# Key factor and key decay of the HGRN heads moved into the log domain, with the Pool, DVE, ACT and PE hand-offs rearranged to match

A Trainium2 kernel in raw Bass, reviewed for correctness before it was run.

## The reference

~~~python
import jax, jax.numpy as jnp
from jax import lax
import numpy as np
D_MODEL = 1024
BATCH = 1
SEQ = 256
DEPTH = 1
DEC_BATCH = 1
DEC_SEQ = 64
PAST_LEN = 128
CHUNK = 64
A_HEADS = 8
A_DK = 128
A_DV = 128
D_A = A_HEADS * A_DK
D_B = D_MODEL // 2
CONV_K = 31
N_EXPERTS = 16
N_GROUPS = 4
EXP_PER_GROUP = N_EXPERTS // N_GROUPS
TOP_K = 2
D_FF = D_MODEL
MASK_SCORE = -1.0e4
N_IN = 4 * D_A + 2 * D_B + 2 * D_MODEL
SPLITS = [D_A, 2 * D_A, 3 * D_A, 4 * D_A, 4 * D_A + D_B, 4 * D_A + 2 * D_B,
          4 * D_A + 2 * D_B + D_MODEL]
DN_ALPHA = (2 * DEPTH) ** 0.25
DN_BETA = (8 * DEPTH) ** -0.25
LN_EPS = 1e-5
kernel_name = "hgrn2_conformer_gated_moe_stream_step"
def layer_norm(x, g, b):
    xf = x.astype(jnp.float32)
    mu = jnp.mean(xf, -1, keepdims=True)
    var = jnp.mean(jnp.square(xf - mu), -1, keepdims=True)
    return ((xf - mu) * lax.rsqrt(var + LN_EPS) * g + b).astype(x.dtype)
def rms_norm(x, g):
    xf = x.astype(jnp.float32)
    return xf * lax.rsqrt(jnp.mean(xf * xf, -1, keepdims=True) + LN_EPS) * g
def hgrn_lower_bounds(lb_logits):
    p = jax.nn.softmax(lb_logits.astype(jnp.float32), axis=0)
    return jnp.cumsum(p, axis=0) - p[0]
def gla_block(S, q, k, v, logf):
    L = q.shape[2]
    b = jnp.cumsum(logf, axis=2)
    causal = jnp.tril(jnp.ones((L, L), dtype=jnp.float32))[None, None, :, :, None]
    diff = b[:, :, :, None, :] - b[:, :, None, :, :]
    decay = jnp.exp(jnp.minimum(diff, 0.0)) * causal
    attn = jnp.einsum('bhtd,bhsd,bhtsd->bhts', q, k, decay)
    o = (jnp.einsum('bhts,bhsv->bhtv', attn, v)
         + jnp.einsum('bhtd,bhdv->bhtv', q * jnp.exp(b), S))
    b_last = b[:, :, -1:, :]
    k_dec = k * jnp.exp(b_last - b)
    S_new = (jnp.exp(b_last[:, :, 0, :])[..., None] * S
             + jnp.einsum('bhsd,bhsv->bhdv', k_dec, v))
    return S_new, o
def hgrn_scan(S0, q, k, v, logf):
    B, H, T, _ = q.shape
    n = T // CHUNK
    def to_blocks(a):
        return a.reshape(B, H, n, CHUNK, a.shape[-1]).transpose(2, 0, 1, 3, 4)
    def step(S, blk):
        return gla_block(S, *blk)
    S, o = lax.scan(step, S0, (to_blocks(q), to_blocks(k), to_blocks(v), to_blocks(logf)))
    o = o.transpose(1, 2, 0, 3, 4).reshape(B, H, T, -1)
    return S, o
def token_mixer(h, hg_state, conv_hist, lb, blocked, w_in, hg_norm_g, w_o_a,
                conv_w, conv_b, cn_g, cn_b, w_o_b, w_out):
    B, T, _ = h.shape
    f32 = jnp.float32
    proj = jnp.einsum('btd,dn->btn', h, w_in)
    q, f_pre, i_v, g_o, u_a, u_b, gate_a, gate_b = jnp.split(proj, SPLITS, axis=-1)
    zf = f_pre.astype(f32)
    lb = lb.astype(f32)
    logf = jax.nn.log_sigmoid(zf) + jnp.log1p(lb * jnp.exp(-zf))
    k = (1.0 - lb) * jax.nn.sigmoid(-zf)
    def heads(a):
        return a.astype(f32).reshape(B, T, A_HEADS, -1).transpose(0, 2, 1, 3)
    qh = heads(q) * (A_DK ** -0.5)
    kh, vh, lfh = heads(k), heads(i_v), heads(logf)
    S0 = hg_state.astype(f32)
    if blocked:
        S_new, o = hgrn_scan(S0, qh, kh, vh, lfh)
    else:
        S_new, o = gla_block(S0, qh, kh, vh, lfh)
    o = rms_norm(o, hg_norm_g).transpose(0, 2, 1, 3).reshape(B, T, D_A).astype(h.dtype)
    o = o * jax.nn.silu(g_o)
    y_a = jnp.einsum('btc,cd->btd', o, w_o_a)
    u = u_a * jax.nn.sigmoid(u_b)
    u_full = jnp.concatenate([conv_hist.astype(u.dtype), u], axis=1)
    c = lax.conv_general_dilated(
        u_full, conv_w[:, None, :].astype(u.dtype), window_strides=(1,), padding='VALID',
        dimension_numbers=('NWC', 'WIO', 'NWC'), feature_group_count=D_B) + conv_b
    c = jax.nn.silu(layer_norm(c, cn_g, cn_b))
    y_b = jnp.einsum('btc,cd->btd', c, w_o_b)
    new_conv = u_full[:, -(CONV_K - 1):, :]
    m = jax.nn.sigmoid(gate_a) * y_a + jax.nn.sigmoid(gate_b) * y_b
    out = jnp.einsum('btd,de->bte', m, w_out)
    return out, S_new, new_conv
def moe(h, w_router, router_bias, w_gate, w_up, w_down):
    B, T, _ = h.shape
    f32 = jnp.float32
    logits = jnp.einsum('btd,de->bte', h, w_router).astype(f32)
    scores = jax.nn.softmax(logits, axis=-1)
    sel = scores + router_bias.astype(f32)
    sel_g = sel.reshape(B, T, N_GROUPS, EXP_PER_GROUP)
    group_score = lax.top_k(sel_g, TOP_K)[0].sum(-1)
    g_idx = jnp.argmax(group_score, axis=-1)
    group_mask = jax.nn.one_hot(g_idx, N_GROUPS, dtype=jnp.bool_)[..., None]
    masked = jnp.where(group_mask, sel_g, MASK_SCORE).reshape(B, T, N_EXPERTS)
    _, e_idx = lax.top_k(masked, TOP_K)
    w_sel = jnp.take_along_axis(scores, e_idx, axis=-1)
    w_sel = w_sel / jnp.sum(w_sel, -1, keepdims=True)
    gates = jnp.sum(jax.nn.one_hot(e_idx, N_EXPERTS, dtype=f32) * w_sel[..., None], axis=-2)
    gates = gates.astype(h.dtype)
    y = jnp.zeros_like(h)
    for e in range(N_EXPERTS):
        a = jnp.einsum('btd,df->btf', h, w_gate[e])
        u = jnp.einsum('btd,df->btf', h, w_up[e])
        y = y + gates[..., e:e + 1] * jnp.einsum('btf,fd->btd', jax.nn.silu(a) * u, w_down[e])
    return y
def trunk(x, hg_state, conv_state, blocked, p):
    (ln_in_g, ln_in_b, w_in, lb_logits, hg_norm_g, w_o_a, conv_w, conv_b, cn_g, cn_b,
     w_o_b, w_out, ln1_g, ln1_b, w_router, router_bias, w_gate_e, w_up_e, w_down_e,
     ln2_g, ln2_b) = p
    lbs = hgrn_lower_bounds(lb_logits)
    x = layer_norm(x, ln_in_g, ln_in_b)
    new_hg, new_conv = [], []
    for l in range(DEPTH):
        mix, S_l, c_l = token_mixer(x, hg_state[l], conv_state[l], lbs[l], blocked,
                                    w_in[l], hg_norm_g[l], w_o_a[l], conv_w[l], conv_b[l],
                                    cn_g[l], cn_b[l], w_o_b[l], w_out[l])
        x = layer_norm(DN_ALPHA * x + mix, ln1_g[l], ln1_b[l])
        ff = moe(x, w_router, router_bias, w_gate_e[l], w_up_e[l], w_down_e[l])
        x = layer_norm(DN_ALPHA * x + ff, ln2_g[l], ln2_b[l])
        new_hg.append(S_l.astype(x.dtype))
        new_conv.append(c_l.astype(x.dtype))
    return x, jnp.stack(new_hg), jnp.stack(new_conv)
def setup_inputs(seed: int = 0) -> dict:
    key = jax.random.key(seed)
    ks = jax.random.split(key, 32)
    n = lambda i, s: jax.random.normal(ks[i], s, jnp.float32)
    return {
        "x_prompt": n(0, (BATCH, SEQ, D_MODEL)),
        "x_sample": n(1, (DEC_BATCH, DEC_SEQ, D_MODEL)),
        "state_hgrn": 0.3 * n(2, (DEPTH, DEC_BATCH, A_HEADS, A_DK, A_DV)),
        "state_conv": 0.5 * n(3, (DEPTH, DEC_BATCH, CONV_K - 1, D_B)),
        "ln_in_g": 1.0 + 0.05 * n(4, (D_MODEL,)),
        "ln_in_b": 0.05 * n(5, (D_MODEL,)),
        "w_in": n(6, (DEPTH, D_MODEL, N_IN)) * D_MODEL ** -0.5,
        "lb_logits": 0.5 * n(7, (DEPTH, D_A)),
        "hg_norm_g": 1.0 + 0.05 * n(8, (DEPTH, A_DV)),
        "w_o_a": n(9, (DEPTH, D_A, D_MODEL)) * (D_A ** -0.5 * DN_BETA),
        "conv_w": n(10, (DEPTH, CONV_K, D_B)) * CONV_K ** -0.5,
        "conv_b": 0.02 * n(11, (DEPTH, D_B)),
        "cn_g": 1.0 + 0.05 * n(12, (DEPTH, D_B)),
        "cn_b": 0.05 * n(13, (DEPTH, D_B)),
        "w_o_b": n(14, (DEPTH, D_B, D_MODEL)) * (D_B ** -0.5 * DN_BETA),
        "w_out": n(15, (DEPTH, D_MODEL, D_MODEL)) * (D_MODEL ** -0.5 * DN_BETA),
        "ln1_g": 1.0 + 0.05 * n(16, (DEPTH, D_MODEL)),
        "ln1_b": 0.05 * n(17, (DEPTH, D_MODEL)),
        "w_router": n(18, (D_MODEL, N_EXPERTS)) * D_MODEL ** -0.5,
        "router_bias": 0.01 * n(19, (N_EXPERTS,)),
        "w_gate_e": n(20, (DEPTH, N_EXPERTS, D_MODEL, D_FF)) * D_MODEL ** -0.5,
        "w_up_e": n(21, (DEPTH, N_EXPERTS, D_MODEL, D_FF)) * D_MODEL ** -0.5,
        "w_down_e": n(22, (DEPTH, N_EXPERTS, D_FF, D_MODEL)) * (D_FF ** -0.5 * DN_BETA),
        "ln2_g": 1.0 + 0.05 * n(23, (DEPTH, D_MODEL)),
        "ln2_b": 0.05 * n(24, (DEPTH, D_MODEL)),
    }
def reference(x_prompt, x_sample, state_hgrn, state_conv, ln_in_g, ln_in_b, w_in, lb_logits,
              hg_norm_g, w_o_a, conv_w, conv_b, cn_g, cn_b, w_o_b, w_out, ln1_g, ln1_b,
              w_router, router_bias, w_gate_e, w_up_e, w_down_e, ln2_g, ln2_b):
    p = (ln_in_g, ln_in_b, w_in, lb_logits, hg_norm_g, w_o_a, conv_w, conv_b, cn_g, cn_b,
         w_o_b, w_out, ln1_g, ln1_b, w_router, router_bias, w_gate_e, w_up_e, w_down_e,
         ln2_g, ln2_b)
    bp = x_prompt.shape[0]
    hg0 = jnp.zeros((DEPTH, bp, A_HEADS, A_DK, A_DV), x_prompt.dtype)
    cv0 = jnp.zeros((DEPTH, bp, CONV_K - 1, D_B), x_prompt.dtype)
    y_prompt, hg_prompt, conv_prompt = trunk(x_prompt, hg0, cv0, True, p)
    y_sample, hg_sample, conv_sample = trunk(x_sample, state_hgrn, state_conv, False, p)
    return (y_prompt, y_sample, hg_prompt, conv_prompt, hg_sample, conv_sample)
_drawn_inputs = setup_inputs
def setup_inputs(seed=0):
    import zlib
    import numpy as np
    out = dict(_drawn_inputs(seed))
    spreads = {}
    factors = {'state_hgrn': 6.875, 'hg_norm_g': 4.051, 'conv_b': 4.279, 'cn_g': 4.054, 'cn_b': 3.331}
    for name, (base, spread) in spreads.items():
        noise = np.random.default_rng([zlib.crc32(name.encode()), seed]).standard_normal(out[name].shape)
        drawn = base * np.exp(spread * noise) if base else spread * noise
        out[name] = __import__('jax').numpy.asarray(drawn.astype(out[name].dtype))
    for name, factor in factors.items():
        out[name] = (out[name] * factor).astype(out[name].dtype)
    return out
~~~

## The kernel before

This version passed the check below.

Parts that the change does not touch are left out, as marked.

~~~python
from contextlib import ExitStack
import concourse.bass as bass
from concourse import mybir
F32 = mybir.dt.float32
F32R = mybir.dt.float32r
BF16 = mybir.dt.bfloat16
I32 = mybir.dt.int32
ALU = mybir.AluOpType
ACT = mybir.ActivationFunctionType
AX_X = mybir.AxisListType.X
P = 128
D = 1024
KT = D // P
SEQ, DEC = 256, 64
T = SEQ + DEC
HEADS = 8
DB = 512
CT = DB // P
TAPS = 31
HALO = TAPS - 1
UW = HALO + SEQ + HALO + DEC
CW = UW - HALO
NE = 16
GR = 4
CAP = 64
PAIRS = NE // 2
ROUNDS = T // CAP
RING = 4
SLOTS = 8
EXTRA = (3, 11, 23)
FILL = [2, 7, 3, 6, 0, 4, 1, 5, 8]
RING_ONLY = 4
PARTS = 12
EPS = 1e-5
ALPHA = 2.0 ** 0.25
QSCALE = float(P) ** -0.5
MASK_SCORE = -1.0e4
TILES = [(0, 128), (128, 128), (256, 64)]
LV = [64, 32, 16, 8, 4, 2, 1]
BLK = 64
LW = 7 * BLK
LEVEL_BANKS = [4, 5, 2]
NG = 12
XO = [0] + [256 + i * T for i in range(6)]
XW = 256 + 6 * T
COFF = {"ident": 0, "reset": 128, "tri": 128 + T, "i64": 256 + T, "i16": 320 + T, "i4": 336 + T}
CWID = 340 + T
PV, PH, PG, PB, PARAMS = 0, CT * 64, CT * 64 + 9, CT * 64 + 17, CT * 64 + 25
# ... lines 49 to 64 left out
X_COPIES = ("T1", "T3", "L0", "L1", "T6", "L2", "L3", "L4", "L5", "L6", "L7")
ORDER = [2, 0, 1]
X1_BANKS = [6, 7, 4, 5, 0, 1]
LOGIT_BANKS = [6, 7, 4]
U_BANKS = [(0, 1), (2, 3), (5, 7), (1, 3)]
GATE_BANKS = [4, 6, 7, 3]
OA_BANKS = [0, 1, 2, 5]
OB_BANKS = [3, 4, 0, 1]
class Chain:
    def __init__(self, eng, sem, per=0):
        self.eng, self.sem, self.per, self.base, self.n = eng, sem, per, 0, 0
    def turn(self, i):
        self.base, self.n = (i * self.per if self.per else 0), 0
    def __call__(self, ins):
        self.n += 1
        ins.then_inc(self.sem, 1)
        self.eng.wait_ge(self.sem, self.base + self.n)
    def end(self):
        assert self.n == self.per, (self.n, self.per)
def signal(eng, ins, sem, value):
    ins.then_inc(sem, 1)
    eng.wait_ge(sem, value)
def build(nc, a, o):
    with ExitStack() as ctx:
        def sb(name, shape, dt=F32):
            return ctx.enter_context(nc.sbuf_tensor(name, shape, dt))
        def sem(name):
            return ctx.enter_context(nc.semaphore(name))
        with ExitStack() as early:
            x_at, w_at = 8 * D, 16 * D
            split_t, split_x, _, split_w = (early.enter_context(nc.sbuf_tensor(name, [P, n], F32R)) for name, n in (
# ... lines 96 to 98 left out
        QN = D // 4
# ... lines 100 to 124 left out
        AR = 15824
        OUT_AT = 9024
        with ExitStack() as early:
            mix_r = early.enter_context(nc.sbuf_tensor("mix_r", [P, 2 * KT * T], F32R))
            _, out_hi, _, one_r, out_lo = (early.enter_context(nc.sbuf_tensor(name, [P, n], F32R)) for name, n in (
                ("mix_gap", OUT_AT - 2 * KT * T), ("out_hi", D), ("pick_gap", 768), ("one_r", 384), ("out_lo", D)))
        ar = sb("ar", [P, AR])
        ps = ctx.enter_context(nc.psum_tensor("ps", [P, 8, 512], F32))
        def carve(first, *sizes):
            out, at = [], first
            for n in sizes:
# ... lines 136 to 141 left out
        tri = cst[:, COFF["tri"]:COFF["tri"] + P]
        i64 = cst[:, COFF["i64"]:COFF["i64"] + CAP]
        i16 = cst[:, COFF["i16"]:COFF["i16"] + NE]
        i4 = cst[:, COFF["i4"]:COFF["i4"] + GR]
        x0f, _, maskf = carve(0, 3 * D, 2 * D + DB + P, LW)
        x0 = x0f.rearrange("p (t n) -> p t n", t=3)
        ucf, sgu_f, acc, alI = carve(9100, CT * UW, 2 * T, CW, P)
        uc = ucf.rearrange("p (b n) -> p b n", b=CT)
        sgu = sgu_f.rearrange("p (b n) -> p b n", b=2)
        (hq, hk, hV, he, hw, hls, hb, heb, hqeb, hkde, hkT, hAM, hAS, hSA, hosq, hrs, hebl, _, hSst, hSo) = carve(
            0, 2 * T, 2 * T, 384, T, T, T, T, T, T, T, 384, 3 * LW, 384, P, T, T, 4, 892, 2 * P, 2 * P)
        two = lambda v: v.rearrange("p (b n) -> p b n", b=2)
        hq, hk, hSst, hSo, hebl = two(hq), two(hk), two(hSst), two(hSo), two(hebl)
        hV, hkT, hAS, hAM = (v.rearrange("p (b n) -> p b n", b=3) for v in (hV, hkT, hAS, hAM))
        X = [ring[:, 0, b].rearrange("p k n -> p (k n)")[:, 0:XW] for b in range(2)]
        mTf, sgbf, _, t12f, cnf, csq = carve(0, KT * T, KT * T, 2 * T, 2 * T, CT * T, CT * CW)
        gb1f = carve(7680, 2 * D)[0]
        ncv = carve(OUT_AT, 2 * DB)[0]
        crs = acc
        csum = carve(10624, CW)[0]
        mT = mTf.rearrange("p (k n) -> p k n", k=KT)
        sgb = sgbf.rearrange("p (k n) -> p k n", k=KT)
        sgl = carve(2 * KT * T, KT * T)[0].rearrange("p (k n) -> p k n", k=KT)
        t12 = t12f.rearrange("p (b n) -> p b n", b=2)
        cn = cnf.rearrange("p (c n) -> p c n", c=CT)
        csq = csq.rearrange("p (c n) -> p c n", c=CT)
        ncv = ncv.rearrange("p (s n) -> p s n", s=2)
        moved, wrt, rb = carve(10760, 512, KT * NE, NE)
        gb1 = gb1f.rearrange("p (g n) -> p g n", g=2)
        gb_in = carve(2 * KT * T, 2 * D)[0].rearrange("p (g n) -> p g n", g=2)
# ... lines 172 to 181 left out
        APART = 3 * D + 512
# ... lines 183 to 192 left out
        rt = rt.rearrange("p (w t n) -> p w t n", w=3, t=3)
        cur = [v.rearrange("p (w t e) -> p w t e", w=2, t=3) for v in (cur0, cur1)]
        flag = cnti[:, 0:1].bitcast(I32)
        stats4 = carve(4 * D + KT * NE + NE + 3 * NE, 72)[0].rearrange("p (t c s) -> p t c s", t=3, c=4)
        const_in, ident_in, params_in = (sem(n) for n in ("const_in", "ident_in", "params_in"))
        wf_in, wq_in = sem("wf_in"), sem("wq_in")
# ... lines 199 to 202 left out
        u_done, sgu_ready, u_ready, conv_done, conv_step = (sem(n) for n in ("u_done", "sgu_ready", "u_ready", "conv_done", "conv_step"))
        xh_ready, xl_ready, whi_ready, wlo_ready, uhi_ready, ulo_ready, thi_ready, tlo_ready = (
            sem(n) for n in ("xh_ready", "xl_ready", "whi_ready", "wlo_ready", "uhi_ready", "ulo_ready", "thi_ready", "tlo_ready"))
        wg_in = [sem(f"wg_in{b}") for b in range(2)]
        wb_in = sem("wb_in")
        yb_done, mb_ready = sem("yb_done"), sem("mb_ready")
        wh_in = [sem(f"wh_in{b}") for b in range(2)]
        st_in = [sem(f"st_in{b}") for b in range(2)]
        names = ("f_done q_done v_done ls_ready w_ready k_ready b_ready dr_ready dl_ready E_ready q_sb ac_ready "
                 "kde_ready xr_ready xk_ready a_done am_ready as_ready qeb_ready kdec_ready kT_done kT_sb s_done sa_sb o_done "
                 "osq_ready rms_done rstd_ready rstd_exp o_out so_ready so_stored hc_dve hp_dve hc_act hp_act hc_pool hp_pool fold_ready v_sb round")
        h = {n: sem(n) for n in names.split()}
        tailT_done, csum_ready = sem("tailT_done"), sem("csum_ready")
        cstat_done, cdiff_ready, csq_ready, crs_ready, cz_ready, cn_ready = (
            sem(n) for n in ("cstat_done", "cdiff_ready", "csq_ready", "crs_ready", "cz_ready", "cn_ready"))
        wt_in = [sem(f"wt_in{j}") for j in range(4)]
        t_done, sgt_ready, og_ready, oa_done, m_ready = sem("t_done"), sem("sgt_ready"), sem("og_ready"), sem("oa_done"), sem("m_ready")
        wo_in = sem("wo_in")
        norm_in, router_in = (sem(n) for n in ("norm_in", "router_in"))
        mix_done, var1, rstd1, x1_ready, x1T_done, x1T_sb = (sem(n) for n in ("mix_done", "var1", "rstd1", "x1_ready", "x1T_done", "x1T_sb"))
        wo_high, wo_low, mix_high, mix_low_ready, mix_halves = (
            sem(n) for n in ("wo_high", "wo_low", "mix_high", "mix_low_ready", "mix_halves"))
        yacc_ready = sem("yacc_ready")
# ... lines 226 to 257 left out
        SLOT, PC = 8 * D, D
# ... lines 259 to 280 left out
        XT_D = {int(c[1]): j + 1 for j, c in enumerate(X_COPIES) if c[0] == "T"}
        XL = {int(c[1]): j + 1 for j, c in enumerate(X_COPIES) if c[0] == "L"}
        XH, XT_A = {}, {}
# ... lines 284 to 291 left out
        def _(sp):
# ... lines 293 to 305 left out
            def load_state(i, b):
                sp.dma_start(hSst[:, b, :], a["state_hgrn"][0, 0, bass.ds(2 * i + b, 1)].rearrange("o p n -> (o p) n")).then_inc(st_in[b], 16)
            def load_pair(b, tiles):
                for s, c in enumerate(tiles):
# ... lines 310 to 349 left out
            with sp.Fori(1, 4) as i:
                for b in range(2):
                    sp.wait_ge(h["v_done"], 2 * i + b - 1)
                    load_head(i, b)
                    sp.wait_ge(h["so_ready"], 2 * i + b - 1)
                    sp.wait_ge(h["o_done"], 2 * i + b - 1)
                    load_state(i, b)
            for b in range(2):
# ... lines 358 to 446 left out
        def _(pe):
# ... lines 448 to 475 left out
            def cur_f(i, b, first):
                pe.wait_ge(wlo_ready, 2 * (2 * i + b) + 1)
                if not first:
                    pe.wait_ge(h["ls_ready"], 2 * i + b)
                project(0, piece(wh, 0), piece(wl, 0)).then_inc(h["f_done"], 1)
            def cur_q(i, b, first):
# ... lines 482 to 485 left out
            def value_tile(b, t):
                t0, n = TILES[t]
                for k in range(KT):
                    last = mm(ps[0:n, 3, t * P:t * P + P], xT[:, k, t0:t0 + n], sh[:, b, 3, k, :], k == 0, k == KT - 1)
                return last
            def cur_v(i, b, first, after_rms=False):
                pe.wait_ge(wh_in[b], i * 48 + (16, 48)[b])
                if not first:
                    pe.wait_ge(h["v_sb"], 2 * i + b)
                if after_rms:
                    pe.wait_ge(h["rstd_ready"], 2 * i + b - 1)
                value_tile(b, 0)
                value_tile(b, 1)
                value_tile(b, 2).then_inc(h["v_done"], 1)
            def levels(i, b, first):
                n1 = 2 * i + b
                pe.wait_ge(h["xr_ready"], n1 + 1)
                pe.wait_ge(h["xk_ready"], n1 + 1)
                if not first:
                    pe.wait_ge(h["am_ready"], 2 * n1)
                    pe.wait_ge(h["ac_ready"], n1)
                for t, (t0, n) in enumerate(TILES):
                    bank = LEVEL_BANKS[t]
                    for lv in range(1, 8):
                        for m in range(n // BLK):
                            s0 = t0 + BLK * m
                            if lv < 7:
                                lo = ro = X[b][:, XO[lv] + s0:XO[lv] + s0 + BLK]
                            else:
                                lo, ro = hk[:, b, s0:s0 + BLK], hq[:, b, s0:s0 + BLK]
                            last = mm(ps[BLK * m:BLK * m + BLK, bank, (lv - 1) * BLK:lv * BLK], lo, ro, True, True)
                    if t < 2:
                        last = mm(ps[0:BLK, bank, LW:LW + BLK], X[b][:, t0:t0 + BLK], X[b][:, t0 + BLK:t0 + 2 * BLK], True, True)
                    if t:
                        last.then_inc(h["a_done"], 1)
            def prev_kT(i, b, first):
                pe.wait_ge(h["kdec_ready"], 2 * i + b + 1)
                if not first:
                    pe.wait_ge(h["so_ready"], 2 * i + b)
                for t, (t0, n) in enumerate(TILES):
                    last = pe.transpose(ps[0:n, 7, t * P:t * P + P], hkde[:, t0:t0 + n], ident)
                last.then_inc(h["kT_done"], 1)
            def prev_states(i, b):
                n1 = 2 * i + b
                pe.wait_ge(h["kT_sb"], n1 + 1)
                pe.wait_ge(h["v_sb"], n1 + 1)
                for t, (t0, n) in enumerate(TILES):
                    last = mm(ps[:, 7, t * P:t * P + P], hkT[0:n, t, :], hV[0:n, t, :], True, True)
                last.then_inc(h["s_done"], 1)
            def prev_out(i, b, first):
                n1 = 2 * i + b
                if not first:
                    pe.wait_ge(h["o_out"], n1 + 1)
                pe.wait_ge(st_in[b], i * 16 + 16)
                pe.wait_ge(h["qeb_ready"], n1 + 1)
                pe.wait_ge(h["sa_sb"], n1 + 1)
                pe.wait_ge(h["as_ready"], 2 * n1 + 2)
                pe.wait_ge(h["ac_ready"], n1 + 1)
                mm(ps[:, 6, 0:128], hV[:, 0, :], hAS[:, 0, :], True, True)
                mm(ps[:, 6, 128:256], hSA, hqeb[:, 128:256], True, False)
                mm(ps[:, 6, 128:256], hV[:, 1, :], hAS[:, 1, :], False, True)
                mm(ps[:, 6, 256:320], hSst[:, b, :], hqeb[:, 256:320], True, False)
                mm(ps[:, 6, 256:320], hV[0:64, 2, :], hAS[0:64, 2, 0:64], False, True).then_inc(h["o_done"], 1)
            def rms(i, b, bank=3):
                n1 = 2 * i + b
                pe.wait_ge(h["q_sb" if bank == 1 else "v_sb"], n1 + 2)
                pe.wait_ge(h["osq_ready"], n1 + 1)
                mm(ps[:, bank, 0:T], ones, hosq, True, True).then_inc(h["rms_done"], 1)
            def head_turn(cur, prev, pprev, first=False, first_prev=False):
                if first:
                    first_f()
# ... lines 557 to 581 left out
            def conv_gate(c):
                pe.wait_ge(ulo_ready, 2 * c + 2)
                project(U_BANKS[c][1], u_hi[c % 2][1][1], u_lo[c % 2][1][1]).then_inc(u_done, 1)
            pe.wait_ge(h["ls_ready"], 8)
            conv_value(0)
            rms(3, 0, 1)
# ... lines 588 to 591 left out
            prev_states(3, 1)
            pe.wait_ge(h["am_ready"], 16)
            conv_value(1)
            prev_out(3, 1, False)
# ... lines 596 to 598 left out
            pe.wait_ge(h["ac_ready"], 8)
            mm(ps[:, 4, 0:T], ones, hosq, True, True).then_inc(h["rms_done"], 1)
            conv_value(2)
            pe.wait_ge(h["so_ready"], 8)
# ... lines 603 to 684 left out
            for k in range(KT):
                pe.wait_ge(mb_ready, k + 1)
                for hf in range(2):
                    mm(sides[hf], mT[:, k, SEQ:T], so_k[:, hf, k, :], k == 0, k == KT - 1).then_inc(mix_halves, 1)
                if k == 0:
                    for kk in range(4):
# ... lines 691 to 929 left out
        def _(act):
# ... lines 931 to 956 left out
            def u_high(c, q):
# ... lines 958 to 962 left out
                else:
                    act.wait_ge(h["a_done"], 14)
                signal(act, act.activation(u_hi[c % 2][q][1], su[:, c, q].rearrange("p k n -> p (k n)"), ACT.Copy), uhi_ready, 2 * c + q + 1)
            def t_high(i, b, q, first=False):
# ... lines 967 to 972 left out
            act.wait_ge(x0_mid, 1)
            signal(act, act.activation(x0[:, 0, :], x0[:, 0, :], ACT.Identity, scale=rstd3[:, 0:1], bias=shift0[:, :]), x0_mid, 2)
            rstd_of(var0, rstd0, step, 1)
            w_high(0, 0, 0, True)
# ... lines 977 to 979 left out
            for k in range(KT):
                if k in XT_D:
                    act.wait_ge(xl_ready, XT_D[k])
                    signal(act, act.activation(xhk[:, k, :], xT[:, k, :], ACT.Copy), xh_ready, XH[k])
                else:
                    act.wait_ge(x0T_done, k + 1)
                    signal(act, act.activation(xhk[:, k, :], ps[:, k, 0:T], ACT.Identity, scale=g_in[:, k:k + 1], bias=b_in[:, k:k + 1]), xh_ready, XH[k])
                    signal(act, act.activation(xT[:, k, :], ps[:, k, 0:T], ACT.Identity, scale=g_in[:, k:k + 1], bias=b_in[:, k:k + 1]), xh_ready, XT_A[k])
            act.wait_ge(setup_done, 2)
            step(act.activation(lnolb[:, :], olb[:, :], ACT.Ln))
            def forget(i, b, first):
                n = 2 * i + b
                cc.turn(n)
                act.wait_ge(h["f_done"], n + 1)
                if not (first and b == 0):
                    act.wait_ge(h["ls_ready"], n)
                cc(act.activation(he, ps[:, 0, 0:T], ACT.Abs))
                if not (first and b == 0):
                    act.wait_ge(h["b_ready"], n)
                cc(act.activation(hw, ps[:, 0, 0:T], ACT.Exp, scale=-1.0))
                cc(act.activation(he, he, ACT.Exp, scale=-1.0))
                cc(act.activation(he, he, ACT.Ln, bias=one1[:, :]))
                signal(act, act.activation(hw, hw, ACT.Ln, scale=lb[:, bass.ds(n, 1)], bias=one1[:, :]), h["w_ready"], n + 1)
            def q_copy(i, b, first):
                n = 2 * i + b
                act.wait_ge(h["q_done"], n + 1)
                if not first:
                    act.wait_ge(h["a_done"], 2 * n - 2)
                    act.wait_ge(h["qeb_ready"], n - 1)
                signal(act, act.activation(hq[:, b, :], ps[:, 1, 0:T], ACT.Copy, scale=QSCALE), h["q_sb"], n + 1)
            def key_exp(i, b):
                n = 2 * i + b
                act.wait_ge(h["ls_ready"], n + 1)
                signal(act, act.activation(hk[:, b, :], hk[:, b, :], ACT.Exp, bias=lnolb[:, bass.ds(n, 1)]), h["k_ready"], n + 1)
            def v_copy(i, b, first):
                n = 2 * i + b
                act.wait_ge(h["v_done"], n + 1)
                if not first:
                    act.wait_ge(h["o_done"], n)
                cc(act.activation(hV[:, 0:2, :], ps[:, 3, 0:256].rearrange("p (t n) -> p t n", t=2), ACT.Copy))
                signal(act, act.activation(hV[0:64, 2, :], ps[0:64, 3, 256:384], ACT.Copy), h["v_sb"], n + 1)
            def level_exp(i, b):
                n = 2 * i + b
                act.wait_ge(h["dr_ready"], n + 1)
                act.wait_ge(h["dl_ready"], n + 1)
                signal(act, act.activation(X[b], X[b], ACT.Exp), h["E_ready"], n + 1)
            def tile_exp(i, b, first):
                n = 2 * i + b
                if not first:
                    act.wait_ge(h["qeb_ready"], n)
                    act.wait_ge(h["kT_done"], n)
                cc(act.activation(heb, hb, ACT.Exp))
                for t, (t0, c) in enumerate(TILES):
                    last = act.activation(hkde[:, t0:t0 + c], hb[:, t0:t0 + c], ACT.Exp, scale=-1.0, bias=hb[:, t0 + c - 1:t0 + c])
                    signal(act, last, h["kde_ready"], 3 * n + t + 1)
            def prev_states(i, b, first):
                n = 2 * i + b
                act.wait_ge(h["kT_done"], n + 1)
                if not first:
                    act.wait_ge(h["s_done"], n)
                pc.turn(n)
                pc(act.activation(hkT[:, 0:2, :], ps[:, 7, 0:256].rearrange("p (t n) -> p t n", t=2), ACT.Copy))
                signal(act, act.activation(hkT[0:64, 2, :], ps[0:64, 7, 256:384], ACT.Copy), h["kT_sb"], n + 1)
            def prev_cross(i, b, first):
                n = 2 * i + b
                act.wait_ge(h["am_ready"], 2 * n + 1)
                if not first:
                    act.wait_ge(h["o_done"], n)
                signal(act, act.activation(hAS[0:BLK, 0:2, BLK:P], ps[0:BLK, 4:6, LW:LW + BLK], ACT.Copy), h["ac_ready"], n + 1)
            def prev_sa(i, b, first):
                n = 2 * i + b
                act.wait_ge(h["s_done"], n + 1)
                if not first:
                    act.wait_ge(h["so_ready"], n)
                    act.wait_ge(h["o_done"], n)
                signal(act, act.activation(hSA, ps[:, 7, 0:P], ACT.Copy), h["sa_sb"], n + 1)
            def prev_square(i, b, first):
                n = 2 * i + b
                act.wait_ge(h["o_done"], n + 1)
                if not first:
                    act.wait_ge(h["rms_done"], n)
                signal(act, act.activation(hosq, ps[:, 6, 0:T], ACT.Square), h["osq_ready"], n + 1)
            def store_states(i, b):
                n = 2 * i + b
                act.wait_ge(h["so_ready"], n + 1)
                for s, name in enumerate(("new_hgrn_prompt", "new_hgrn_sample")):
                    act.dma_start(o[name][0, 0, bass.ds(n, 1)].rearrange("o p n -> (o p) n"), hSo[:, s, :]).then_inc(h["so_stored"], 16)
            def pprev_rms(i, b, bank=3):
                n = 2 * i + b
# ... lines 1069 to 1071 left out
                signal(act, act.activation(hrs, hrs, ACT.Exp, scale=-0.5), h["rstd_exp"], n + 1)
            def head_turn(cur, nxt, prev, pprev, first=False, first_prev=False):
                forget(*cur, first or first_prev)
                if pprev:
# ... lines 1076 to 1269 left out
                        late_pair(PAIRS // 2 * r + i, 1)
                act.preload_act_table_set("natural_log_exp_and_others")
                for t in range(3):
                    rstd_of(var2, rstd2, step, t, 3)
        @block.gpsimd
        def _(pool):
            pool.wait_ge(wf_in, 16)
            pool.wait_ge(whi_ready, 1)
            signal(pool, pool.tensor_tensor(piece(wl, 0), sh[:, 0, 0].rearrange("p k n -> p (k n)"), piece(whF, 0), ALU.subtract), wlo_ready, 1)
            cc = Chain(pool, h["hc_pool"], 12)
            pc = Chain(pool, h["hp_pool"], 1)
            def key_decay(i, b):
                n = 2 * i + b
                cc.turn(n)
                pool.wait_ge(h["b_ready"], n + 1)
                for lv, hs in enumerate(LV):
                    w = SEQ if lv == 0 else T
                    xv = X[b][:, XO[lv]:XO[lv] + w].rearrange("p (m s) -> p m s", s=2 * hs)[:, :, 0:hs]
                    bv = hb[:, 0:w].rearrange("p (m s) -> p m s", s=2 * hs)
                    ins = pool.tensor_tensor(xv, bv[:, :, hs - 1:hs].to_broadcast([P, w // (2 * hs), hs]), bv[:, :, 0:hs], ALU.subtract)
                    if lv < 6:
                        cc(ins)
                signal(pool, ins, h["dl_ready"], n + 1)
            def key_side(i, b):
                n = 2 * i + b
                pool.wait_ge(h["E_ready"], n + 1)
                pool.wait_ge(h["k_ready"], n + 1)
                for lv, hs in enumerate(LV):
                    w = SEQ if lv == 0 else T
                    xv = X[b][:, XO[lv]:XO[lv] + w].rearrange("p (m s) -> p m s", s=2 * hs)[:, :, 0:hs]
                    kv = hk[:, b, 0:w].rearrange("p (m s) -> p m s", s=2 * hs)[:, :, 0:hs]
                    ins = pool.tensor_tensor(xv, xv, kv, ALU.mult)
                    if lv < 6:
                        cc(ins)
                signal(pool, ins, h["xk_ready"], n + 1)
                cc.end()
            def level_sums(i, b, first):
                n = 2 * i + b
                pc.turn(n)
                pool.wait_ge(h["fold_ready"], n + 1)
                if not first:
                    pool.wait_ge(h["o_done"], n)
                pc(pool.tensor_tensor(hAM[:, :, 0:2 * BLK], hAM[:, :, 0:2 * BLK], hAM[:, :, 2 * BLK:4 * BLK], ALU.add))
                signal(pool, pool.tensor_tensor(hAS[BLK:P, 0:2, BLK:P], hAM[BLK:P, 0:2, 0:BLK], hAM[BLK:P, 0:2, BLK:2 * BLK], ALU.add), h["as_ready"], 2 * n + 1)
                signal(pool, pool.tensor_tensor(hAS[0:BLK, :, 0:BLK], hAM[0:BLK, :, 0:BLK], hAM[0:BLK, :, BLK:2 * BLK], ALU.add), h["as_ready"], 2 * n + 2)
                pc.end()
            def head_turn(cur, prev, first_prev=False):
                if cur:
                    key_decay(*cur)
                if prev:
                    level_sums(*prev, first_prev)
                if cur:
                    key_side(*cur)
            head_turn((0, 0), None)
            head_turn((0, 1), (0, 0), True)
            with pool.Fori(1, 4) as i:
                head_turn((i, 0), (i - 1, 1))
                head_turn((i, 1), (i, 0))
            head_turn(None, (3, 1))
            pool.wait_ge(tlo_ready, 2 * NG)
            for c in range(1, CT):
                pool.wait_ge(conv_done, c + 1)
                ins = pool.tensor_tensor(csum, cT[:, 0, :] if c == 1 else csum, cT[:, c, :], ALU.add)
                if c < CT - 1:
                    signal(pool, ins, h["hc_pool"], 12 * HEADS + c)
            ins.then_inc(csum_ready, 1)
        @block.vector
        def _(dve):
            step = Chain(dve, dve_step)
            step(dve.memset(one1[:, :], 1.0))
            step(dve.memset(eps1[:, :], EPS))
# ... lines 1341 to 1388 left out
            def u_low(c, q):
                dve.wait_ge(uhi_ready, 2 * c + q + 1)
                signal(dve, dve.tensor_tensor(u_lo[c % 2][q][1], su[:, c, q].rearrange("p k n -> p (k n)"), u_hi[c % 2][q][0], ALU.subtract), ulo_ready, 2 * c + q + 1)
            dve.wait_ge(wlo_ready, 1)
            dve.wait_ge(wq_in, 16)
            w_low(0, 0, 1)
            dve.wait_ge(const_in, 32)
            step(dve.tensor_copy(mask, maskf))
            step(dve.memset(hAS[BLK:P, 0:2, 0:BLK], 0.0))
            step(dve.memset(hAM[BLK:P, 2, :], 0.0))
            signal(dve, dve.memset(hrs, 0.0), h["o_out"], 1)
            cc = Chain(dve, h["hc_dve"], 15)
            pc = Chain(dve, h["hp_dve"], 1)
            def forget_in(i, b, first):
                n = 2 * i + b
                cc.turn(n)
                dve.wait_ge(h["w_ready"], n + 1)
                cc(dve.scalar_tensor_tensor(hls, ps[:, 0, 0:T], 0.0, he, ALU.min, ALU.subtract))
                if not first:
                    dve.wait_ge(h["a_done"], 2 * n - 2)
                signal(dve, dve.tensor_tensor(hk[:, b, :], hls, ps[:, 0, 0:T], ALU.subtract), h["ls_ready"], n + 1)
                cc(dve.tensor_tensor(hls, hls, hw, ALU.add))
                if not (first and b == 0):
                    dve.wait_ge(h["kde_ready"], 3 * n)
                    dve.wait_ge(h["dl_ready"], n)
                signal(dve, dve.tensor_tensor_scan(hb, reset, hls, 0.0, ALU.mult, ALU.add), h["b_ready"], n + 1)
            def level_decay(i, b):
                n = 2 * i + b
                for lv, hs in enumerate(LV):
                    w = SEQ if lv == 0 else T
                    xv = X[b][:, XO[lv]:XO[lv] + w].rearrange("p (m s) -> p m s", s=2 * hs)
                    bv = hb[:, 0:w].rearrange("p (m s) -> p m s", s=2 * hs)
                    ins = dve.tensor_tensor(xv[:, :, hs:2 * hs], bv[:, :, hs:2 * hs], bv[:, :, hs - 1:hs].to_broadcast([P, w // (2 * hs), hs]), ALU.subtract)
                    if lv < 6:
                        cc(ins)
                signal(dve, ins, h["dr_ready"], n + 1)
            def query_side(i, b):
                n = 2 * i + b
                dve.wait_ge(h["E_ready"], n + 1)
                dve.wait_ge(h["q_sb"], n + 1)
                for lv, hs in enumerate(LV):
                    w = SEQ if lv == 0 else T
                    xv = X[b][:, XO[lv]:XO[lv] + w].rearrange("p (m s) -> p m s", s=2 * hs)[:, :, hs:2 * hs]
                    qv = hq[:, b, 0:w].rearrange("p (m s) -> p m s", s=2 * hs)[:, :, hs:2 * hs]
                    ins = dve.tensor_tensor(xv, xv, qv, ALU.mult)
                    if lv < 6:
                        cc(ins)
                signal(dve, ins, h["xr_ready"], n + 1)
            def carry_side(i, b, first):
                n = 2 * i + b
                dve.wait_ge(h["kde_ready"], 3 * n + 3)
                dve.wait_ge(h["k_ready"], n + 1)
                cc(dve.tensor_copy(hebl[:, b, :], heb[:, SEQ - 1:T:DEC]))
                if not first:
                    dve.wait_ge(h["o_done"], n)
                signal(dve, dve.tensor_tensor(hqeb, heb, hq[:, b, :], ALU.mult), h["qeb_ready"], n + 1)
                signal(dve, dve.tensor_tensor(hkde, hkde, hk[:, b, :], ALU.mult), h["kdec_ready"], n + 1)
                cc.end()
            def level_mask(i, b, first):
                n = 2 * i + b
                dve.wait_ge(h["a_done"], 2 * n + 1)
                if not first:
                    dve.wait_ge(h["as_ready"], 2 * n - 1)
                wide = mask.rearrange("p (o n) -> p o n", o=1).to_broadcast([P, 2, LW])
                signal(dve, dve.tensor_tensor(hAM[:, 0:2, :], ps[:, 4:6, 0:LW], wide, ALU.mult), h["am_ready"], 2 * n + 1)
            def last_mask(i, b, first):
                n = 2 * i + b
                dve.wait_ge(h["a_done"], 2 * n + 2)
                if not first:
                    dve.wait_ge(h["as_ready"], 2 * n)
                signal(dve, dve.tensor_tensor(hAM[0:BLK, 2, :], ps[0:BLK, LEVEL_BANKS[2], 0:LW], mask[0:BLK, :], ALU.mult), h["am_ready"], 2 * n + 2)
            def level_fold(i, b):
                n = 2 * i + b
                signal(dve, dve.tensor_tensor(hAM[:, :, 0:3 * BLK], hAM[:, :, 0:3 * BLK], hAM[:, :, 4 * BLK:LW], ALU.add), h["fold_ready"], n + 1)
            def prev_final(i, b, first):
                n = 2 * i + b
                pc.turn(n)
                dve.wait_ge(h["sa_sb"], n + 1)
                if not first:
                    dve.wait_ge(h["so_stored"], 32 * n)
                pc(dve.scalar_tensor_tensor(hSo[:, 0, :], hSA, hebl[:, b, 0:1], ps[:, 7, P:2 * P], ALU.mult, ALU.add))
                dve.wait_ge(st_in[b], i * 16 + 16)
                signal(dve, dve.scalar_tensor_tensor(hSo[:, 1, :], hSst[:, b, :], hebl[:, b, 1:2], ps[:, 7, 2 * P:3 * P], ALU.mult, ALU.add), h["so_ready"], n + 1)
                pc.end()
            def pprev_out(i, b):
                n = 2 * i + b
                dve.wait_ge(h["rstd_exp"], n + 1)
                signal(dve, dve.scalar_tensor_tensor(oT[:, bass.ds(n, 1), :].rearrange("p o n -> p (o n)"), ps[:, 6, 0:T], hv[:, 8:9], hrs, ALU.mult, ALU.mult), h["o_out"], n + 2)
            def head_turn(cur, nxt, prev, pprev, first=False, first_prev=False):
                forget_in(*cur, first or first_prev)
                if prev:
                    level_mask(*prev, first_prev)
                    last_mask(*prev, first_prev)
                    level_fold(*prev)
                level_decay(*cur)
                if pprev:
                    pprev_out(*pprev)
                if nxt:
                    w_low(*nxt, 0)
                else:
                    u_low(0, 0)
                if prev:
                    prev_final(*prev, first_prev)
                if first:
                    w_low(*nxt, 1)
                query_side(*cur)
                carry_side(*cur, first)
                if nxt is None:
                    u_low(0, 1)
                elif not first:
                    w_low(*nxt, 1)
            head_turn((0, 0), (0, 1), None, None, first=True)
            head_turn((0, 1), (1, 0), (0, 0), None, first_prev=True)
            with dve.Fori(1, 3) as i:
                head_turn((i, 0), (i, 1), (i - 1, 1), (i - 1, 0))
                head_turn((i, 1), (i + 1, 0), (i, 0), (i - 1, 1))
            head_turn((3, 0), (3, 1), (2, 1), (2, 0))
            head_turn((3, 1), None, (3, 0), (2, 1))
            level_mask(3, 1, False)
            last_mask(3, 1, False)
            level_fold(3, 1)
            pprev_out(3, 0)
            u_low(1, 0)
            u_low(1, 1)
            vc = Chain(dve, conv_step)
            def conv_gate(c):
                b = c % 2
                vc(dve.tensor_copy(uc[:, c, HALO + SEQ:2 * HALO + SEQ], vt[:, c, 34:64]))
                dve.wait_ge(sgu_ready, c + 1)
                vc(dve.tensor_tensor(uc[:, c, HALO:HALO + SEQ], ps[:, U_BANKS[c][0], 0:SEQ], sgu[:, b, 0:SEQ], ALU.mult))
# ... lines 1519 to 1585 left out
            for c in range(1, CT):
                ins = dve.tensor_tensor(csq[:, 0, :], csq[:, 0, :], csq[:, c, :], ALU.add)
                if c < CT - 1:
                    step(ins)
            ins.then_inc(csum_ready, 1)
            recurrent(5)
            dve.wait_ge(crs_ready, 1)
# ... lines 1593 to 1878 left out
_SMALL = ["ln_in_g", "ln_in_b", "lb_logits", "hg_norm_g", "conv_w", "conv_b", "cn_g", "cn_b", "state_conv"]
_INS = ["x_prompt", "x_sample", "state_hgrn", "state_conv", "ln_in_g", "ln_in_b", "w_in", "lb_logits", "hg_norm_g", "w_o_a",
        "conv_w", "conv_b", "cn_g", "cn_b", "w_o_b", "w_out", "ln1_g", "ln1_b", "w_router", "router_bias", "w_gate_e",
        "w_up_e", "w_down_e", "ln2_g", "ln2_b"]
_OUTS = [("y_prompt", (1, SEQ, D)), ("y_sample", (1, DEC, D)), ("new_hgrn_prompt", (1, 1, HEADS, P, P)), ("new_conv_prompt", (1, 1, HALO, DB)),
         ("new_hgrn_sample", (1, 1, HEADS, P, P)), ("new_conv_sample", (1, 1, HALO, DB))]
def kernel(**inputs):
# ... lines 1886 to 1905 left out
    for name, v in given.items():
        arrays[f"in_{name}"] = v
        a[name] = nc.dram_tensor(f"in_{name}", v.shape, mybir.dt.from_np(v.dtype), kind="ExternalInput").ap()
    for name, shape in _OUTS:
        o[name] = nc.dram_tensor(f"out_{name}", shape, F32, kind="ExternalOutput").ap()
# ... lines 1911 to 1914 left out
~~~

## The change

The change stops multiplying decays by `k` after the exponential. DVE builds `hnc = hlk + lnolb - hb` once per head, which is log k minus the running decay, so that the level exponential and the tile exponential yield k-weighted keys directly. The Pool pass `key_side` and the DVE product into `hkde` disappear, and PE then waits on the exponentials themselves. `pprev_out` also moves ahead of `level_decay` on DVE.

~~~diff
--- before.py
+++ after.py
@@ -147,10 +147,10 @@
         x0 = x0f.rearrange("p (t n) -> p t n", t=3)
         ucf, sgu_f, acc, alI = carve(9100, CT * UW, 2 * T, CW, P)
         uc = ucf.rearrange("p (b n) -> p b n", b=CT)
         sgu = sgu_f.rearrange("p (b n) -> p b n", b=2)
-        (hq, hk, hV, he, hw, hls, hb, heb, hqeb, hkde, hkT, hAM, hAS, hSA, hosq, hrs, hebl, _, hSst, hSo) = carve(
-            0, 2 * T, 2 * T, 384, T, T, T, T, T, T, T, 384, 3 * LW, 384, P, T, T, 4, 892, 2 * P, 2 * P)
+        (hq, hk, hV, he, hw, hls, hb, heb, hqeb, hkde, hkT, hAM, hAS, hSA, hosq, hrs, hebl, hlk, hnc, _, hSst, hSo) = carve(
+            0, 2 * T, 2 * T, 384, T, T, T, T, T, T, T, 384, 3 * LW, 384, P, T, T, 4, T, T, 892 - 2 * T, 2 * P, 2 * P)
         two = lambda v: v.rearrange("p (b n) -> p b n", b=2)
         hq, hk, hSst, hSo, hebl = two(hq), two(hk), two(hSst), two(hSo), two(hebl)
         hV, hkT, hAS, hAM = (v.rearrange("p (b n) -> p b n", b=3) for v in (hV, hkT, hAS, hAM))
         X = [ring[:, 0, b].rearrange("p k n -> p (k n)")[:, 0:XW] for b in range(2)]
@@ -208,12 +208,13 @@
         yb_done, mb_ready = sem("yb_done"), sem("mb_ready")
         wh_in = [sem(f"wh_in{b}") for b in range(2)]
         st_in = [sem(f"st_in{b}") for b in range(2)]
         names = ("f_done q_done v_done ls_ready w_ready k_ready b_ready dr_ready dl_ready E_ready q_sb ac_ready "
-                 "kde_ready xr_ready xk_ready a_done am_ready as_ready qeb_ready kdec_ready kT_done kT_sb s_done sa_sb o_done "
+                 "kde_ready xr_ready nc_ready a_done am_ready as_ready qeb_ready kT_done kT_sb s_done sa_sb o_done "
                  "osq_ready rms_done rstd_ready rstd_exp o_out so_ready so_stored hc_dve hp_dve hc_act hp_act hc_pool hp_pool fold_ready v_sb round")
         h = {n: sem(n) for n in names.split()}
         tailT_done, csum_ready = sem("tailT_done"), sem("csum_ready")
+        lnolb_ready = sem("lnolb_ready")
         cstat_done, cdiff_ready, csq_ready, crs_ready, cz_ready, cn_ready = (
             sem(n) for n in ("cstat_done", "cdiff_ready", "csq_ready", "crs_ready", "cz_ready", "cn_ready"))
         wt_in = [sem(f"wt_in{j}") for j in range(4)]
         t_done, sgt_ready, og_ready, oa_done, m_ready = sem("t_done"), sem("sgt_ready"), sem("og_ready"), sem("oa_done"), sem("m_ready")
@@ -499,9 +500,9 @@
                 value_tile(b, 2).then_inc(h["v_done"], 1)
             def levels(i, b, first):
                 n1 = 2 * i + b
                 pe.wait_ge(h["xr_ready"], n1 + 1)
-                pe.wait_ge(h["xk_ready"], n1 + 1)
+                pe.wait_ge(h["E_ready"], n1 + 1)
                 if not first:
                     pe.wait_ge(h["am_ready"], 2 * n1)
                     pe.wait_ge(h["ac_ready"], n1)
                 for t, (t0, n) in enumerate(TILES):
@@ -518,9 +519,9 @@
                         last = mm(ps[0:BLK, bank, LW:LW + BLK], X[b][:, t0:t0 + BLK], X[b][:, t0 + BLK:t0 + 2 * BLK], True, True)
                     if t:
                         last.then_inc(h["a_done"], 1)
             def prev_kT(i, b, first):
-                pe.wait_ge(h["kdec_ready"], 2 * i + b + 1)
+                pe.wait_ge(h["kde_ready"], 3 * (2 * i + b) + 3)
                 if not first:
                     pe.wait_ge(h["so_ready"], 2 * i + b)
                 for t, (t0, n) in enumerate(TILES):
                     last = pe.transpose(ps[0:n, 7, t * P:t * P + P], hkde[:, t0:t0 + n], ident)
@@ -985,9 +986,9 @@
                     act.wait_ge(x0T_done, k + 1)
                     signal(act, act.activation(xhk[:, k, :], ps[:, k, 0:T], ACT.Identity, scale=g_in[:, k:k + 1], bias=b_in[:, k:k + 1]), xh_ready, XH[k])
                     signal(act, act.activation(xT[:, k, :], ps[:, k, 0:T], ACT.Identity, scale=g_in[:, k:k + 1], bias=b_in[:, k:k + 1]), xh_ready, XT_A[k])
             act.wait_ge(setup_done, 2)
-            step(act.activation(lnolb[:, :], olb[:, :], ACT.Ln))
+            signal(act, act.activation(lnolb[:, :], olb[:, :], ACT.Ln), lnolb_ready, 1)
             def forget(i, b, first):
                 n = 2 * i + b
                 cc.turn(n)
                 act.wait_ge(h["f_done"], n + 1)
@@ -1009,9 +1010,9 @@
                 signal(act, act.activation(hq[:, b, :], ps[:, 1, 0:T], ACT.Copy, scale=QSCALE), h["q_sb"], n + 1)
             def key_exp(i, b):
                 n = 2 * i + b
                 act.wait_ge(h["ls_ready"], n + 1)
-                signal(act, act.activation(hk[:, b, :], hk[:, b, :], ACT.Exp, bias=lnolb[:, bass.ds(n, 1)]), h["k_ready"], n + 1)
+                signal(act, act.activation(hk[:, b, :], hlk, ACT.Exp, bias=lnolb[:, bass.ds(n, 1)]), h["k_ready"], n + 1)
             def v_copy(i, b, first):
                 n = 2 * i + b
                 act.wait_ge(h["v_done"], n + 1)
                 if not first:
@@ -1028,10 +1029,11 @@
                 if not first:
                     act.wait_ge(h["qeb_ready"], n)
                     act.wait_ge(h["kT_done"], n)
                 cc(act.activation(heb, hb, ACT.Exp))
+                act.wait_ge(h["nc_ready"], n + 1)
                 for t, (t0, c) in enumerate(TILES):
-                    last = act.activation(hkde[:, t0:t0 + c], hb[:, t0:t0 + c], ACT.Exp, scale=-1.0, bias=hb[:, t0 + c - 1:t0 + c])
+                    last = act.activation(hkde[:, t0:t0 + c], hnc[:, t0:t0 + c], ACT.Exp, bias=hb[:, t0 + c - 1:t0 + c])
                     signal(act, last, h["kde_ready"], 3 * n + t + 1)
             def prev_states(i, b, first):
                 n = 2 * i + b
                 act.wait_ge(h["kT_done"], n + 1)
@@ -1275,34 +1277,22 @@
         def _(pool):
             pool.wait_ge(wf_in, 16)
             pool.wait_ge(whi_ready, 1)
             signal(pool, pool.tensor_tensor(piece(wl, 0), sh[:, 0, 0].rearrange("p k n -> p (k n)"), piece(whF, 0), ALU.subtract), wlo_ready, 1)
-            cc = Chain(pool, h["hc_pool"], 12)
+            cc = Chain(pool, h["hc_pool"], 6)
             pc = Chain(pool, h["hp_pool"], 1)
             def key_decay(i, b):
                 n = 2 * i + b
                 cc.turn(n)
-                pool.wait_ge(h["b_ready"], n + 1)
+                pool.wait_ge(h["nc_ready"], n + 1)
                 for lv, hs in enumerate(LV):
                     w = SEQ if lv == 0 else T
                     xv = X[b][:, XO[lv]:XO[lv] + w].rearrange("p (m s) -> p m s", s=2 * hs)[:, :, 0:hs]
-                    bv = hb[:, 0:w].rearrange("p (m s) -> p m s", s=2 * hs)
-                    ins = pool.tensor_tensor(xv, bv[:, :, hs - 1:hs].to_broadcast([P, w // (2 * hs), hs]), bv[:, :, 0:hs], ALU.subtract)
+                    bv, nv = (v[:, 0:w].rearrange("p (m s) -> p m s", s=2 * hs) for v in (hb, hnc))
+                    ins = pool.tensor_tensor(xv, bv[:, :, hs - 1:hs].to_broadcast([P, w // (2 * hs), hs]), nv[:, :, 0:hs], ALU.add)
                     if lv < 6:
                         cc(ins)
                 signal(pool, ins, h["dl_ready"], n + 1)
-            def key_side(i, b):
-                n = 2 * i + b
-                pool.wait_ge(h["E_ready"], n + 1)
-                pool.wait_ge(h["k_ready"], n + 1)
-                for lv, hs in enumerate(LV):
-                    w = SEQ if lv == 0 else T
-                    xv = X[b][:, XO[lv]:XO[lv] + w].rearrange("p (m s) -> p m s", s=2 * hs)[:, :, 0:hs]
-                    kv = hk[:, b, 0:w].rearrange("p (m s) -> p m s", s=2 * hs)[:, :, 0:hs]
-                    ins = pool.tensor_tensor(xv, xv, kv, ALU.mult)
-                    if lv < 6:
-                        cc(ins)
-                signal(pool, ins, h["xk_ready"], n + 1)
                 cc.end()
             def level_sums(i, b, first):
                 n = 2 * i + b
                 pc.turn(n)
@@ -1317,10 +1307,8 @@
                 if cur:
                     key_decay(*cur)
                 if prev:
                     level_sums(*prev, first_prev)
-                if cur:
-                    key_side(*cur)
             head_turn((0, 0), None)
             head_turn((0, 1), (0, 0), True)
             with pool.Fori(1, 4) as i:
                 head_turn((i, 0), (i - 1, 1))
@@ -1405,14 +1393,17 @@
                 dve.wait_ge(h["w_ready"], n + 1)
                 cc(dve.scalar_tensor_tensor(hls, ps[:, 0, 0:T], 0.0, he, ALU.min, ALU.subtract))
                 if not first:
                     dve.wait_ge(h["a_done"], 2 * n - 2)
-                signal(dve, dve.tensor_tensor(hk[:, b, :], hls, ps[:, 0, 0:T], ALU.subtract), h["ls_ready"], n + 1)
+                if not (first and b == 0):
+                    dve.wait_ge(h["k_ready"], n)
+                signal(dve, dve.tensor_tensor(hlk, hls, ps[:, 0, 0:T], ALU.subtract), h["ls_ready"], n + 1)
                 cc(dve.tensor_tensor(hls, hls, hw, ALU.add))
                 if not (first and b == 0):
                     dve.wait_ge(h["kde_ready"], 3 * n)
                     dve.wait_ge(h["dl_ready"], n)
                 signal(dve, dve.tensor_tensor_scan(hb, reset, hls, 0.0, ALU.mult, ALU.add), h["b_ready"], n + 1)
+                signal(dve, dve.scalar_tensor_tensor(hnc, hlk, lnolb[:, bass.ds(n, 1)], hb, ALU.add, ALU.subtract), h["nc_ready"], n + 1)
             def level_decay(i, b):
                 n = 2 * i + b
                 for lv, hs in enumerate(LV):
                     w = SEQ if lv == 0 else T
@@ -1435,15 +1426,13 @@
                         cc(ins)
                 signal(dve, ins, h["xr_ready"], n + 1)
             def carry_side(i, b, first):
                 n = 2 * i + b
-                dve.wait_ge(h["kde_ready"], 3 * n + 3)
-                dve.wait_ge(h["k_ready"], n + 1)
+                dve.wait_ge(h["kde_ready"], 3 * n + 1)
                 cc(dve.tensor_copy(hebl[:, b, :], heb[:, SEQ - 1:T:DEC]))
                 if not first:
                     dve.wait_ge(h["o_done"], n)
                 signal(dve, dve.tensor_tensor(hqeb, heb, hq[:, b, :], ALU.mult), h["qeb_ready"], n + 1)
-                signal(dve, dve.tensor_tensor(hkde, hkde, hk[:, b, :], ALU.mult), h["kdec_ready"], n + 1)
                 cc.end()
             def level_mask(i, b, first):
                 n = 2 * i + b
                 dve.wait_ge(h["a_done"], 2 * n + 1)
@@ -1479,11 +1468,11 @@
                 if prev:
                     level_mask(*prev, first_prev)
                     last_mask(*prev, first_prev)
                     level_fold(*prev)
-                level_decay(*cur)
                 if pprev:
                     pprev_out(*pprev)
+                level_decay(*cur)
                 if nxt:
                     w_low(*nxt, 0)
                 else:
                     u_low(0, 0)
@@ -1496,8 +1485,9 @@
                 if nxt is None:
                     u_low(0, 1)
                 elif not first:
                     w_low(*nxt, 1)
+            dve.wait_ge(lnolb_ready, 1)
             head_turn((0, 0), (0, 1), None, None, first=True)
             head_turn((0, 1), (1, 0), (0, 0), None, first_prev=True)
             with dve.Fori(1, 3) as i:
                 head_turn((i, 0), (i, 1), (i - 1, 1), (i - 1, 0))
~~~

## The check

The check is the build for the chip, then a run in the instruction-level simulator with its race detector on. The run must end, and the outputs must be finite and agree with the reference within bounds. The ways it can end:

A. it passes
B. a data race: two accesses to the same memory (SBUF, PSUM or DRAM) that nothing orders, a PSUM bank conflict among them
C. a semaphore race: a wait that different increments can meet, or an increment or clear that is not ordered with a wait and can change what the wait sees
D. deadlock or hang: instructions wait on each other for ever, whether the build finds the cycle, the simulator stops, or the run times out
E. NaN or inf turns up in an output or on the way
F. wrong values: finite, but they differ from the reference by more than the check allows
G. a read of memory that was never written or still holds another tile's data, or an access out of bounds
H. the build refuses the kernel: no space, an operand or instruction that the hardware rules do not allow, or a check of the builder such as low-precision accumulation
I. the chip stops the program with an error

## The review, before the run

**Layout.** The carve has 22 names and 22 sizes. `hlk` takes 6788..7108 and `hnc` 7108..7428. The gap left is 892 - 640 = 252, so `hSst` stays at 7680. Of the late views that cover this range, `cnf` (6400..7680) and `sgl` (5120..7680) already overlapped `hrs` or `hosq`, so they already had to wait for the heads.

**`hlk`.** DVE writes it, and ACT `key_exp` and DVE itself read it. The new `dve.wait_ge(h["k_ready"], n)` protects the rewrite. Safe.

**`hnc`.** DVE writes it after waiting for `kde_ready` 3n and `dl_ready` n, which cover the previous turn's ACT and Pool readers. Both readers then wait for `nc_ready` n+1. Safe.

**`lnolb`.** DVE is a new reader and waits for `lnolb_ready` before the first turn. Safe.

**`hk`.** ACT now writes it. The `a_done` 2n-2 wait still precedes `ls_ready`, so PE's reads of turn n-2 are finished. PE's level 7 reads `hk` with no explicit `k_ready` wait. That holds if `key_exp` precedes `level_exp` in ACT's turn, because `signal` makes ACT wait for its own increment. The body of that turn is not shown.

**`X[b]`.** Pool writes after `nc_ready`, which follows the `a_done` 2n-2 wait on DVE. PE waits for `E_ready` and `xr_ready`. Safe.

**`heb`, `hkde`.** The first `kde_ready` increment of a turn follows the awaited `heb` exponential, so 3n+1 is enough for `carry_side`. PE waits for 3n+3 before the transposes. The overwrite still waits for `kT_done` and `qeb_ready`. Safe.

**`pprev_out` before `level_decay`.** This needs ACT's `rstd_exp` before ACT blocks on `dr_ready`. ACT's turn runs `forget` and then `if pprev:`, which suggests that order.

**Numerics.** `hlk` is min(z,0) - ln(1+e^-|z|) - z, the log-sigmoid of -z. Adding ln(1-lb) gives log k. Every decay added to it is at most zero, so nothing overflows.

**Pool counts.** `Chain(pool, h["hc_pool"], 12)` becomes 6, because `key_side` contributed the other six increments. `key_decay` makes six (lv 0 to 5), so `cc.end()` holds. The base for turn n is 6n, matching the semaphore throughout the loop. Pool has eight turns with a `cur`: two static ones and 3 × 2 from `Fori(1, 4)`. `hc_pool` therefore ends at 8 × 6 = 48, where it used to end at 96.

The same semaphore is used again after the heads, in Pool's convolution sum:

`signal(pool, ins, h["hc_pool"], 12 * HEADS + c)`

No hunk touches this line. The line offset is -12 both after the preceding Pool hunk and at the next DVE hunk, so nothing between them was edited. At c = 1 the add raises `hc_pool` from 48 to 49, and Pool then waits for 12 × 8 + 1 = 97. Only Pool increments this semaphore in the code shown, and Pool is the engine that is blocked. The old version reached 97 exactly here.

Pool therefore never reaches c = 2 or 3, and never issues its `ins.then_inc(csum_ready, 1)`. The consumers of the convolution statistics starve, and the run cannot end even if they did not. The wait should be `6 * HEADS + c`.

This line deserves the least trust. The recurrent heads should complete first, so the stall comes at the convolution's channel sum. An earlier report could come from the unseen ACT order, as a race on `hk`, or from a leftover use of `xk_ready` or `kdec_ready` in the omitted lines.

Chances: A 2%, B 3%, C 1%, D 91%, E 0.5%, F 1%, G 0.5%, H 1%, I 0%.

Forecast: D

## The result

The version deadlocked.

~~~text
DeadlockException: Deadlock detected!
simulate(): machine quiescent with 10 timeline(s) still parked — deadlock:
  core 0 I-1778: parked on SemWait { wait: SyncWait { sync_type: semaphore, id: 183, ant_name: Some("csum_ready"), wait_mode: sem_ge_imm, wait_value: Some(1), wait_reg: None }, receive_overhead_ns: 12 }
  core 0 I-220: parked on SemWait { wait: SyncWait { sync_type: semaphore, id: 185, ant_name: Some("cstat_done"), wait_mode: sem_ge_imm, wait_value: Some(2), wait_reg: None }, receive_overhead_ns: 0 }
  core 0 I-4882: parked on SemWait { wait: SyncWait { sync_type: semaphore, id: 186, ant_name: Some("cdiff_ready"), wait_mode: sem_ge_imm, wait_value: Some(1), wait_reg: None }, receive_overhead_ns: 4 }
  core 0 I-5433: parked on SemWait { wait: SyncWait { sync_type: semaphore, id: 177, ant_name: Some("hc_pool"), wait_mode: sem_ge_imm, wait_value: Some(97), wait_reg: None }, receive_overhead_ns: 8 }
  core 0 I-6572: parked on SemWait { wait: SyncWait { sync_type: semaphore, id: 185, ant_name: Some("cstat_done"), wait_mode: sem_ge_imm, wait_value: Some(1), wait_reg: None }, receive_overhead_ns: 7 }
  core 0 I-6574: parked on DeviceAcquire { device: Engine { engine: DVE, component: WAIT_STAGE }, role: OTHER, parts: DeviceParts { mask: 65535, mode: 0 } }
  core 0 I-6576: parked on DeviceAcquire { device: Engine { engine: DVE, component: WAIT_STAGE }, role: OTHER, parts: DeviceParts { mask: 65535, mode: 0 } }
  core 0 I-6578: parked on DeviceAcquire { device: Engine { engine: DVE, component: WAIT_STAGE }, role: OTHER, parts: DeviceParts { mask: 65535, mode: 0 } }
  core 0 I-6580: parked on DeviceAcquire { device: Engine { engine: DVE, component: WAIT_STAGE }, role: OTHER, parts: DeviceParts { mask: 65535, mode: 0 } }
  core 0 I-6583: parked on DeviceAcquire { device: Engine { engine: DVE, component: WAIT_STAGE }, role: OTHER, parts: DeviceParts { mask: 65535, mode: 0 } }
  Core 0: PL waits for an instruction of its own.
  The program has branches, so an instruction said to be still to come may never run.
  Core 0: PL is stuck at I-5433 (EventSemaphore, just before kernel.py:1320): hc_pool (Sem177) is 49 and must be >= 97. PL I-5434 (TensorTensor, kernel.py:1320) would add 1, but comes 1 instruction after this wait, on the same engine.
  Core 0: ACT is stuck at I-4882 (EventSemaphore, just before kernel.py:1167): cdiff_ready (Sem186) is 0 and must be >= 1. DVE I-6580 (TensorTensor, kernel.py:1569) would add 1, but comes 4 instructions after I-6572, where DVE is stuck.
[cut]
~~~

## The repair

A later version passed the same check. Against the failing version:

~~~diff
--- before.py
+++ after.py
@@ -1313,19 +1313,19 @@
             with pool.Fori(1, 4) as i:
                 head_turn((i, 0), (i - 1, 1))
                 head_turn((i, 1), (i, 0))
             head_turn(None, (3, 1))
             pool.wait_ge(tlo_ready, 2 * NG)
             for c in range(1, CT):
                 pool.wait_ge(conv_done, c + 1)
                 ins = pool.tensor_tensor(csum, cT[:, 0, :] if c == 1 else csum, cT[:, c, :], ALU.add)
                 if c < CT - 1:
-                    signal(pool, ins, h["hc_pool"], 12 * HEADS + c)
+                    signal(pool, ins, h["hc_pool"], 6 * HEADS + c)
             ins.then_inc(csum_ready, 1)
         @block.vector
         def _(dve):
             step = Chain(dve, dve_step)
             step(dve.memset(one1[:, :], 1.0))
             step(dve.memset(eps1[:, :], EPS))
             step(dve.memset(mv[:, :, :], 1.0))
             step(dve.memset(ones, 1.0))
             signal(dve, dve.memset(uc[:, :, 0:HALO], 0.0), setup_done, 1)
~~~

## Why

The cause is a per-turn increment count that was changed in one place and left as a literal in another. The change deletes `key_side` and turns `cc = Chain(pool, h["hc_pool"], 12)` into `cc = Chain(pool, h["hc_pool"], 6)`. The later convolution sum on the same engine keeps `signal(pool, ins, h["hc_pool"], 12 * HEADS + c)`.

Count the increments. `key_decay` loops over seven levels and calls `cc(ins)` for `lv < 6`, which makes six increments per turn. Pool has eight turns with a `cur`: `(0, 0)`, `(0, 1)`, and two in each of the three trips of `pool.Fori(1, 4)`. `hc_pool` therefore stands at 48 after the heads. Before the change it stood at 96, and 12 × 8 + 1 = 97 was met exactly by the first convolution add.

In code order on Pool, the add for `c == 1` comes first and raises the semaphore to 49. The wait for 97 from the same `signal` call comes next. The add for `c == 2` comes after that wait. The tool reports this state: "hc_pool (Sem177) is 49 and must be >= 97", with I-5434, which "would add 1", coming "1 instruction after this wait, on the same engine". Pool is both the waiter and the engine that would have to signal. Even that increment would give only 50.

The other stalls fit as consequences. Pool's `ins.then_inc(csum_ready, 1)` is attached to the `c == 3` add, which is never issued, and a wait for `csum_ready` of 1 is parked. Waits for `cstat_done` and `cdiff_ready` are parked too. DVE is stuck at I-6572 on `cstat_done`. ACT is stuck at I-4882 on `cdiff_ready`, whose increment, DVE I-6580, comes four instructions after I-6572 in DVE's code. The step that leads from `csum_ready` to `cstat_done` lies in lines left out, so that link is inferred.

The repair changes one line, to `6 * HEADS + c`. The waits become 49 for `c == 1` and 50 for `c == 2`, which are the values the semaphore really reaches. This is a cure and not a silencing. Every earlier increment was already waited for by the chain, so 49 can be reached only when the `c == 1` add has completed. The `c == 2` add, which reads `csum`, therefore still runs behind its producer.

The rest of the change has no part in the fault. The `hlk` and `hnc` buffers, `nc_ready`, `lnolb_ready`, the PE waits on `E_ready` and `kde_ready`, and `pprev_out` ahead of `level_decay` all stay as they were in the repaired version, which passed the same check. That pass also covers the order of ACT's turn, which is not printed in full.

The failing run did not end, so it says nothing about output values. The passing run of the repaired version supplies that.

## On a chip

On a chip Pool would also wait for ever, because the code shown has no further increment that can run to lift `hc_pool` from 49 to 97, and the engines that need the convolution sum would stall behind it. The Trainium skill's page "Debugging Trainium Hangs" lists an unsatisfiable semaphore wait among the causes of a kernel hang, which ends in an execution timeout. This rests on the code and that page; no run on a chip is shown.

## The review in hindsight

The review was right, both on the letter and on the line. Its deciding step was to carry the changed count past the head loop and look for other users of the semaphore: "The same semaphore is used again after the heads, in Pool's convolution sum". It then put numbers on both sides, 49 against 97, and the tool printed the same pair.

It also noted that no hunk touches the line, which is what shows it unedited. The equal hunk offsets it cited, -12 before and after, show no more than an unchanged line count, and the repair itself replaces one line by one. Its proposed value, `6 * HEADS + c`, is the repair.

The `cc.end()` assertion would not have exposed the line. It checks that each turn makes `per` increments, and six was correct for each turn. A total over all turns, compared with the absolute value written later, shows the mismatch.

The review left the order of `key_exp` and `level_exp` on ACT open, since that turn is not printed in full. The repaired version passed with the race detector on, so no race on `hk` was found there.

## What to carry to other kernels

When a change alters how many times a semaphore is raised per loop turn, find every later wait on that semaphore and recompute its absolute value from the new total. A multiplier written as a literal, such as `12 * HEADS + c`, does not follow a constructor argument that changes from 12 to 6. A per-turn assertion can hold while a wait after the loop is out of reach, so count increments over all turns, static and looped, and compare the sum with the value awaited.
